# A change to a kernel

A Trainium2 kernel in raw Bass. Each change is traced through the code before it is run; then its result is given, and at the end why.

## The inputs

From the reference program:

~~~python
D_MODEL = 1024
BATCH = 1
SEQ = 512
DEPTH = 1
CHUNK = 64
BAND_CHUNKS = 9
ATTN_HEADS = 8
HEAD_DIM = 64
ATTN_WIDTH = ATTN_HEADS * HEAD_DIM
POOL_WINDOWS = (2, 4, 8, 16)
POOL_GROUPS = len(POOL_WINDOWS)
POOL_WIDTH = D_MODEL // 2
POOL_GROUP_DIM = POOL_WIDTH // POOL_GROUPS
MAX_REL_DIST = 256
N_REL = 2 * MAX_REL_DIST + 1
D_FF = 2816
CONV_WIDTH = 3
N_BRANCH = 2
IN_WIDTH = 3 * ATTN_WIDTH + POOL_WIDTH + N_BRANCH * D_MODEL
EPS = 1e-6
D_MIX = D_MODEL
GDN_HEADS = 4
GDN_DK = 128
GDN_DV = 128
GDN_CHUNK = 64
CONV_K = 4
A_LOG_MIN = 1.0
A_LOG_MAX = 8.0
DIFF_HEADS = 4
DIFF_D = 64
ROPE_THETA = 10000.0
Q_BLOCK = 128
LAMBDA_STD = 0.1
SUBLN_EPS = 1e-5
GDN_QK = GDN_HEADS * GDN_DK
GDN_V = GDN_HEADS * GDN_DV
DIFF_QK = DIFF_HEADS * 2 * DIFF_D
DIFF_V = DIFF_HEADS * 2 * DIFF_D
SPLIT_SIZES = (GDN_QK, GDN_QK, GDN_V, GDN_V, GDN_HEADS, GDN_HEADS,
               DIFF_QK, DIFF_QK, DIFF_V, DIFF_V)
D_IN_PROJ = sum(SPLIT_SIZES)
CONV_CH = 2 * GDN_QK + GDN_V
def setup_inputs(seed=0):
    out = dict(first_inputs(seed))
    for name, value in second_inputs(seed + 1).items():
        if name != "x":
            out[name + "_2"] = value
    return out
def setup_inputs(seed=0):
    import zlib
    import numpy as np
    out = dict(_drawn_inputs(seed))
    spreads = {}
    factors = {'b_gate': 8.0,
     'rel_bias': 4.597,
     'conv_b': 5.731,
     'w_norm_2': 5.555,
     'dt_bias_2': 8.0,
     'gdn_norm_w_2': 8.0,
     'q_norm_w_2': 8.0,
     'k_norm_w_2': 8.0,
     'lambda_q1_2': 6.196,
     'lambda_k1_2': 8.0,
     'subln_w_2': 8.0}
    for name, (base, spread) in spreads.items():
        noise = np.random.default_rng([zlib.crc32(name.encode()), seed]).standard_normal(out[name].shape)
        drawn = base * np.exp(spread * noise) if base else spread * noise
        out[name] = __import__('jax').numpy.asarray(drawn.astype(out[name].dtype))
    for name, factor in factors.items():
        out[name] = (out[name] * factor).astype(out[name].dtype)
    return out
~~~

## The kernel

This version passes the check below. Parts that the changes do not touch are left out, as marked.

~~~python
from contextlib import ExitStack
import concourse.bass as bass
from concourse import mybir
F32 = mybir.dt.float32
F32R = mybir.dt.float32r
ACT = mybir.ActivationFunctionType
ALU = mybir.AluOpType
AXX = mybir.AxisListType.X
P = 128
S = 512
D = 1024
KT = D // P
NT = S // P
# ... lines 14 to 16 left out
GH = 4
DFF = 2816
FT = DFF // P
EPS, SUB_EPS = 1e-6, 1e-5
# ... lines 21 to 24 left out
N_P1, N_MIX, N_WO, N_UP, N_DOWN, N_P2, N_OUT = 32, 8, 8, 2 * FT, 3 * 8, 32, 8
U_MIX = N_P1
U_WO = U_MIX + N_MIX
U_UP = U_WO + N_WO
U_DOWN = U_UP + N_UP
U_P2 = U_DOWN + N_DOWN
# ... lines 31 to 33 left out
G_WO = G_MIX + N_MIX
G_UP = G_WO + N_WO
G_DOWN = G_UP + N_UP
G_P2 = G_DOWN + KT
G_OUT = G_P2 + N_P2
RING = 4
AHEAD = 2
# ... lines 41 to 48 left out
(K_ID, K_UPPER, K_HALVES, K_SWAP, K_NEG_T, K_STRICT_T, K_LEVEL) = range(7)
BLK, N_LEVELS = 32, 7
N_MATS = K_LEVEL + 2
R_ALOG, R_DT, R_LAM = 0, GH, 2 * GH
# ... lines 53 to 60 stand in the diff
        self.place = {s: n + 1 for n, s in enumerate(steps)}
        self.per, self.n = len(steps), 0
    def at(self, turn, step):
        return self.sem, turn * self.per + self.place[step]
    def tick(self, turn, step):
        self.n += 1
        assert self.n == turn * self.per + self.place[step], (turn, step, self.n)
        return self.sem, 1
class Rounds:
    def __init__(self):
        self.chains, self.dense, self.owed, self.n = [], [], 0.0, 0
# ... lines 72 to 82 left out
        for chains in (self.taps, self.chains):
# ... lines 84 to 92 left out
def idle(n):
    for _ in range(n):
        yield
# ... lines 96 to 100 left out
def program(nc, ctx, x_in, w_units, w_ba, cols_in, mats_in, rope_in, rows_in, relb_in, window_in,
            wgrp_in, out):
    pe, dv, ac, gp, sp = nc.tensor, nc.vector, nc.scalar, nc.gpsimd, nc.sync
    place = [(nc.sbuf_base + 31) // 32 * 32]
    def sb(name, shape, dt=F32):
        t = nc.alloc_sbuf_tensor_at(name, shape, dt, offset=place[0])
        size = 4
        for n in shape[1:]:
            size *= n
        place[0] += (size + 31) // 32 * 32
        return t
# ... lines 112 to 119 left out
    ident = sb("ident", [P, P])
    ones = sb("ones", [P, 1])
# ... lines 122 to 124 left out
    sq = sb("sq", [P, 2, S])
    rstd = sb("rstd", [P, NT])
# ... lines 127 to 167 left out
    glog = sb("glog", [P, GH, NT])
    gcum = sb("gcum", [P, GH, NT])
    beta = sb("beta", [P, GH, NT])
    beta_eg = sb("beta_eg", [P, GH, NT])
# ... lines 172 to 189 left out
    EG = ssum
    Zr = sb("Zr", [P, 2, S])
# ... lines 192 to 198 stand in the diff
    r_o = sb("r_o", [P, 2, NT])
    nmax2 = sb("nmax2", [P, 8])
# ... lines 201 to 203 left out
    PS = ctx.enter_context(nc.psum_tensor("PS", [P, 8, S], F32))
    B_SCAN, B_S, B_PT, B_A = 2, (3, 4), 5, (6, 7)
    b6, b7 = PS[:, B_A[0], :], PS[:, B_A[1], :]
    def semaphore(name):
        return ctx.enter_context(nc.semaphore(name))
    def steps(name, names):
        return Steps(nc, ctx, name, names)
    landed = [semaphore(f"unit_landed{s}") for s in range(RING)]
    unit_rounded, unit_split = semaphore("unit_rounded"), semaphore("unit_split")
    unit_used = semaphore("unit_used")
    bank_read = [semaphore(f"bank{b}_read") for b in range(2)]
    UP_BANKS = (0, 1, 4, 5, 6, 7)
# ... lines 216 to 221 stand in the diff
        return bank_read[g % 2], g // 2 + 1
    small_loaded = semaphore("small_loaded")
# ... lines 224 to 267 left out
    gate_pe = steps("gate_tensor", ["rows", "turned", "sums"])
    gate_dv = steps("gate_vector", ["rows", "ba", "one", "beta", "y", "neg", "abs", "two", "soft",
                                    "rate", "glog", "gcum", "end", "beta_eg"])
    gate_ac = steps("gate_scalar", ["eb", "ey", "ln", "decays"])
    conv_ac = semaphore("conv_first_tap")
    conv_taps = [semaphore(f"conv{j}_taps") for j in range(3)]
# ... lines 274 to 283 stand in the diff
    decay_ac = steps("decays_scalar", ["eg", "dt"])
    prep_ac = steps("prep_scalar", ["silu", "sq", "strips", *(
# ... lines 286 to 288 left out
    pair_pe, pair_dv = steps("pair_norm_tensor", ["sums"]), steps("pair_norm_vector", ["ms", "q"])
# ... lines 290 to 307 left out
    onorm_dv = [steps(f"onorm{b}_vector", ["ms", "scaled", "out"]) for b in range(2)]
    onorm_ac = [steps(f"onorm{b}_scalar", ["sq"]) for b in range(2)]
# ... lines 310 to 313 left out
    def mat(k):
        return mats[:, k - 1, :]
    def tok(t):
        return slice(t * P, (t + 1) * P)
# ... lines 318 to 339 left out
    UNIT_PLACE = {n: j for j, n in enumerate(("c0", "c1", "c2", "z0", "z1", "Kr", "Qb", "v"))}
    def unit_steps(st, name, unit):
        for m, _ in enumerate(unit):
# ... lines 343 to 349 stand in the diff
    STAGES = [(0, None), (1, 0), (2, 1), (3, 2)]
    def second_block(rounds_of, first, chains_of, unit_of):
# ... lines 352 to 364 stand in the diff
            while st.chains:
                st(PACE_PREP[a])
            st.fill(1000)
    def tensor_program():
        parts = (lambda r: Hh[:, r, :], lambda r: Hl[:, r, :])
        def products(n, bank, rhs, ks, first=True, last=True, ready=None, done=True):
            s = n % RING
# ... lines 372 to 383 left out
        def group_begins(g):
            before = group_before(g)
            if before is not None:
                pe.wait_ge(*sum_read(before))
            return PS[:, bank_of[g], :]
        def unit(n, g, rhs=parts, ready=None):
            bank = group_begins(g)
# ... lines 391 to 398 left out
        def units_together(n0, g0, lags, turn, squares=None):
# ... lines 400 to 403 left out
            for m in range(KT + max(lags)):
# ... lines 405 to 417 left out
                if squares is not None and m < KT:
                    pe.wait_ge(*norm_sq.at(turn, m))
                    for t in range(NT):
                        ins = pe.matmul(PS[:, 3, t:t + 1], squares[:, m, tok(t)], ones[:],
# ... lines 422 to 425 left out
        def norm_columns(turn):
            pe.wait_ge(*norm_add.at(turn, ("add", KT - 1)))
            for t in range(NT):
                ins = pe.matmul(PS[:, 3, t:t + 1], ssum[:, tok(t)], ones[:], start=True, stop=True)
            ins.then_inc(*norm_pe.tick(turn, "cols"))
# ... lines 431 to 438 stand in the diff
            pe.wait_ge(square_done, (turn + 1) * KT)
            for t in range(NT):
                pe.matmul(PS[:, 3, t:t + 1], ssum[:, tok(t)], ones[:], start=True, stop=False)
                ins = pe.matmul(PS[:, 3, t:t + 1], sq[:, (KT - 1) % 2, tok(t)], ones[:],
                                start=False, stop=True)
# ... lines 444 to 451 stand in the diff
            st = Rounds()
            st.dense = [unit(n0 + 3 + j, n0 + 3 + j) for j in range(5)]
            if i == 0:
                units_together(0, 0, LAGS_START, 0)
# ... lines 456 to 459 left out
                pe.wait_ge(*sum_read(3))
# ... lines 461 to 465 left out
            pe.wait_ge(*sum_read(n0 + 2))
            for t in range(NT):
                ins = pe.transpose(PS[:, 4, tok(t)], V2[:, tok(t)], ident[:])
            ins.then_inc(*att_pe.tick(i, "vt"))
            pe.wait_ge(*sum_read(n0))
            pe.wait_ge(*sum_read(n0 + 1))
            for n in range(NT + 2):
# ... lines 473 to 482 left out
                if n >= 2:
                    c = n - 2
                    pe.wait_ge(*att_ac.at(i, ("turned", c, 1)))
                    if c == 0:
                        pe.wait_ge(*att_dv.at(i, "vt"))
# ... lines 488 to 497 left out
                if 1 <= n <= NT:
                    for a in range(2):
                        pe.wait_ge(*att_dv.at(i, ("scaled", n - 1, a)))
                        if n == 1 and a == 0:
                            pe.wait_ge(*att_dv.at(i, "vt"))
# ... lines 503 to 505 left out
                if n == NT:
                    pe.wait_ge(*sum_read(n0 + 3))
# ... lines 508 to 532 left out
        for j in range(N_MIX):
            n, g = U_MIX + j, G_MIX + j
            bank = group_begins(g)
            if j == 0:
                pe.wait_ge(*att_dv.at(PAIRS - 1, ("lo", NT - 1)))
            drain(products(n, bank, ao, [(k, k) for k in range(4)], done=False))
# ... lines 539 to 564 left out
        for k in range(KT):
            n, g = U_DOWN + 3 * k, G_DOWN + k
            bank = group_begins(g)
            for m, nk in enumerate((KT, KT, FT - 2 * KT)):
                drain(products(n + m, bank, a_parts, [(j, KT * m + j) for j in range(nk)],
                               first=m == 0, last=m == 2, ready=raised if k == 0 else None))
        post_norm(1)
        def gate_chain(st):
# ... lines 573 to 582 left out
            pe.wait_ge(*gate_dv.at(0, "rows"))
            for t in range(NT):
                ins = pe.transpose(PS[:, 5, 2 * GH * t:2 * GH * (t + 1)], gate_rows[:, tok(t)],
                                   ident[0:2 * GH, 0:2 * GH])
# ... lines 587 to 591 left out
            pe.wait_ge(consts_loaded, 48)
            pe.wait_ge(*gate_dv.at(0, "glog"))
            pe.matmul(PS[:, 4, 0:N16], mat(K_UPPER), flat(glog[:]), start=True, stop=True)
# ... lines 595 to 604 stand in the diff
                ins = pe.transpose(bank[:, tok(t)], src[:, tok(t)], ident[:])
            return ins
# ... lines 607 to 612 stand in the diff
                own = slice(t * BLK, (t + 1) * BLK)
                if lv < 5:
                    for n in range(P // BLK):
                        ins = pe.matmul(b6[strip(n), own], LmT[strip(n), P * (lv - 1) + t * BLK:
                                                               P * (lv - 1) + (t + 1) * BLK],
                                        Tc[strip(n), t, :], start=True, stop=True)
                elif lv == 5:
                    for n in (0, 2):
                        ins = pe.matmul(b6[strip(n + 1), own], tiles(LT[:])[strip(n), t, strip(n + 1)],
# ... lines 622 to 627 left out
        def inverse_t(lv):
            for t in range(NT):
# ... lines 630 to 634 left out
                elif lv == 5:
                    for n in (0, 2):
                        pe.matmul(b7[strip(n), own], Yc_[strip(n + 1), t, :], TcT[strip(n + 1), t, :],
                                  start=True, stop=True)
                    ins = pe.matmul(b7[strip(1), own], TcT[strip(1), t, :], Yc_[strip(1), t, :],
                                    start=True, stop=True)
                else:
                    ins = pe.matmul(b7[0:P // 2, 2 * t * BLK:2 * (t + 1) * BLK], Y6[P // 2:, t, :],
                                    tiles(TiT[:])[P // 2:, t, P // 2:], start=True, stop=True)
# ... lines 644 to 655 stand in the diff
            yield
# ... lines 657 to 667 stand in the diff
            turn_tiles(b7, CV).then_inc(*prep_pe.tick(i, "vt"))
# ... lines 669 to 680 stand in the diff
                pe.wait_ge(*prep_dv.at(i, ("t", lv - 1) if lv > 1 else "lm"))
                if lv == 1:
                    pe.wait_ge(*prep_ac.at(i, "strips"))
# ... lines 684 to 687 left out
                inverse_y(lv).then_inc(*prep_pe.tick(i, ("y", lv)))
                yield
                pe.wait_ge(*prep_ac.at(i, ("y", lv)))
                inverse_t(lv).then_inc(*prep_pe.tick(i, ("t", lv)))
                yield
                if lv == 1:
                    while st.scanning:
                        yield
                    turn_tiles(b6, CK).then_inc(*prep_pe.tick(i, "kt"))
                    pe.wait_ge(*prep_dv.at(i, ("t", lv)))
                    per_tile(b7, CK, CQ).then_inc(*prep_pe.tick(i, "qk"))
# ... lines 699 to 701 left out
            per_tile(b6, TiT, Vb).then_inc(*prep_pe.tick(i, "u"))
            per_tile(b7, Kb, TiT).then_inc(*prep_pe.tick(i, "w"))
            yield
# ... lines 705 to 719 stand in the diff
            yield
        def scan(st, i):
            bank = PS[:, B_SCAN, :]
# ... lines 723 to 725 left out
            for c in range(NT):
                own = tok(c)
# ... lines 728 to 742 left out
        def out_norm(i, o, branch, bank):
            yield from idle(6 if branch and i < GH - 1 else 4)
            pe.wait_ge(*onorm_dv[branch].at(i, "scaled"))
            turn_tiles(PS[:, bank, :], o).then_inc(*onorm_pe[branch].tick(i, "turned"))
            yield
        def diff(st, i):
# ... lines 749 to 758 left out
            pe.matmul(s1, mat(K_SWAP), Qs[:, i % 2, :], start=True, stop=True).then_inc(*diff_pe.tick(i, "qs"))
            pe.wait_ge(*sum_read(G_P2 + 8 * i + UNIT_PLACE["v"]))
            if i:
                pe.wait_ge(*onorm_dv[1].at(i - 1, "out"))
            turn_tiles(PS[:, B_PT, :], Vd).then_inc(*diff_pe.tick(i, "vt"))
# ... lines 764 to 766 left out
            pe.matmul(s0, mat(K_SWAP), Ks[:, i % 2, :], start=True, stop=True).then_inc(*diff_pe.tick(i, "ks"))
            yield from idle(4)
            for n in range(NT + 1):
                qt, q_ = NT - 1 - n, NT - n
                nk = (qt + 1) * P
                if n < NT:
                    for a in range(2):
# ... lines 774 to 776 left out
                        elif a == 0:
                            pe.wait_ge(*diff_gp.at(i, ("Kr", "sum")))
# ... lines 779 to 802 left out
        def unit_of(st, a, name):
            j = UNIT_PLACE[name]
            n, g = U_P2 + 8 * a + j, G_P2 + 8 * a + j
            yield from unit_steps(st, name, unit(n, g))
# ... lines 807 to 814 left out
        def projected(st, blocks_, n0, g0):
            for m, (k, r) in enumerate(blocks_):
# ... lines 817 to 819 left out
                bank = group_begins(g) if begin else PS[:, g % 2, :]
# ... lines 821 to 835 left out
        st = Rounds()
        st.chains = [split_outputs(st), scan(st, GH - 1), diff(st, GH - 1)]
        st.dense = [projected(st, OUT_EARLY, U_OUT, G_OUT)]
# ... lines 839 to 843 left out
    def vector_program():
        mult, add, sub = ALU.mult, ALU.add, ALU.subtract
        def split(n):
            if n >= N_UNITS:
                return
            s = n % RING
            dv.wait_ge(unit_rounded, n + 1)
            dv.tensor_tensor(Wl[:, s, :], raw[:, s, :], Wh[:, s, :].bitcast(F32),
                             sub).then_inc(unit_split, 1)
# ... lines 853 to 1013 left out
        for j in range(N_MIX):
# ... lines 1015 to 1023 left out
            dv.wait_ge(*sum_read(g))
            dv.tensor_tensor(tmp[:, b, :], tmp[:, b, :], sq[:, b, :],
                             add).then_inc(*mix_dv.tick(j, "sum"))
# ... lines 1027 to 1033 left out
        def taps(j):
            c, y = conv[:, j // 2 % 2, j % 2, :], tmp[:, j % 2, :]
            dv.wait_ge(up_first, j + 1)
            dv.scalar_tensor_tensor(out=c[:, 1:], in0=y[:, 0:S - 1], scalar=col(C_CONV + 4 * j + 1),
                                    in1=c[:, 1:], op0=mult, op1=add).then_inc(up_taps, 1)
            dv.wait_ge(up_taps, 2 * j + 1)
            dv.scalar_tensor_tensor(out=c[:, 2:], in0=y[:, 0:S - 2], scalar=col(C_CONV + 4 * j),
                                    in1=c[:, 2:], op0=mult, op1=add).then_inc(up_taps, 1)
# ... lines 1042 to 1067 left out
        split(U_UP + 4)
        split(U_UP + 5)
        norm_sums(1)
        norm_row(1)
        for j in range(N_UP):
            dv.wait_ge(unit_used, U_UP + j + 1)
# ... lines 1074 to 1080 stand in the diff
            yield
            dv.wait_ge(*gate_pe.at(0, "rows"))
            dv.tensor_copy(gate_rows, PS[0:2 * GH, 4, :]).then_inc(*gate_dv.tick(0, "rows"))
            yield
            yield
            dv.wait_ge(*gate_pe.at(0, "turned"))
            dv.tensor_tensor(ba[:], PS[:, 5, 0:2 * GH * NT].rearrange("p (t n) -> p n t", t=NT),
                             rstd[:].unsqueeze(1).to_broadcast([P, 2 * GH, NT]),
                             mult).then_inc(*gate_dv.tick(0, "ba"))
            yield
            dv.wait_ge(*gate_ac.at(0, "eb"))
            dv.tensor_scalar(sm[0], sm[0], 1.0, None, add).then_inc(*gate_dv.tick(0, "one"))
            dv.wait_ge(*gate_dv.at(0, "one"))
            dv.reciprocal(beta[:], sm[0]).then_inc(*gate_dv.tick(0, "beta"))
            dv.tensor_tensor(sm[1], ba[:, GH:2 * GH, :], over_cols(rows[:, R_DT:R_DT + GH], NT),
                             add).then_inc(*gate_dv.tick(0, "y"))
            dv.wait_ge(*gate_dv.at(0, "y"))
            dv.tensor_scalar(sm[2], sm[1], -1.0, None, mult).then_inc(*gate_dv.tick(0, "neg"))
            dv.wait_ge(*gate_dv.at(0, "neg"))
            dv.tensor_tensor(sm[2], sm[1], sm[2], ALU.max).then_inc(*gate_dv.tick(0, "abs"))
            dv.wait_ge(*gate_ac.at(0, "ey"))
            dv.tensor_scalar(sm[2], sm[2], 1.0, None, add).then_inc(*gate_dv.tick(0, "two"))
            yield
            dv.wait_ge(*gate_ac.at(0, "ln"))
            dv.scalar_tensor_tensor(out=small[:, 2, :], in0=small[:, 1, :], scalar=0.0,
                                    in1=small[:, 2, :], op0=ALU.max,
                                    op1=add).then_inc(*gate_dv.tick(0, "soft"))
            dv.wait_ge(*gate_dv.at(0, "soft"))
            dv.tensor_tensor(sm[2], sm[2], over_cols(rate[:], NT),
# ... lines 1110 to 1115 stand in the diff
            dv.wait_ge(*gate_pe.at(0, "sums"))
            dv.tensor_copy(flat(gcum[:]), PS[:, 4, 0:N16]).then_inc(*gate_dv.tick(0, "gcum"))
            dv.wait_ge(*gate_dv.at(0, "gcum"))
            dv.tensor_tensor(small[:, 0, :], PS[:, 4, N16:2 * N16], flat(gcum[:]),
                             sub).then_inc(*gate_dv.tick(0, "end"))
            dv.wait_ge(*gate_ac.at(0, "decays"))
# ... lines 1122 to 1132 stand in the diff
            dv.tensor_tensor(tiles(DT[:]), tiles(b6), over_cols(gcum[:, i, :]),
                             sub).then_inc(*prep_dv.tick(i, "d"))
            dv.wait_ge(*prep_pe.at(i, "b"))
            dv.tensor_tensor(tiles(Bm[:]), tiles(b7), over_tiles(mat(K_STRICT_T)),
                             mult).then_inc(*prep_dv.tick(i, "bm"))
            dv.wait_ge(*prep_dv.at(i, "d"))
            dv.tensor_tensor(tiles(DT[:]), tiles(DT[:]), over_tiles(mat(K_NEG_T)),
                             add).then_inc(*prep_dv.tick(i, "dt"))
            yield
            yield from idle(2)
            yield
# ... lines 1144 to 1150 stand in the diff
            dv.tensor_tensor(tiles(Vb[:]), tiles(b7), over_cols(beta[:, i, :]),
                             mult).then_inc(*prep_dv.tick(i, "vb"))
            yield
            dv.wait_ge(*prep_pe.at(i, "kr"))
            dv.tensor_tensor(CK, CK, b6, mult).then_inc(*prep_dv.tick(i, "kn"))
            yield
            yield
            dv.wait_ge(*prep_pe.at(i, "kk"))
            dv.tensor_tensor(LT[:], b7, DT[:], mult).then_inc(*prep_dv.tick(i, "lt0"))
            dv.wait_ge(*prep_dv.at(i, "lt0"))
            dv.tensor_tensor(LT[:], LT[:], Bm[:], mult).then_inc(*prep_dv.tick(i, "lt"))
            dv.wait_ge(*prep_dv.at(i, "lt"))
# ... lines 1163 to 1168 stand in the diff
                dv.wait_ge(*prep_ac.at(i - 1, "wide"))
            dv.tensor_tensor(TcT, LTc, over_chunks(mat(K_LEVEL + 1)[:, 0:BLK]),
                             mult).then_inc(*prep_dv.tick(i, "m0"))
            dv.wait_ge(*prep_dv.at(i, "m0"))
            dv.tensor_tensor(TcT, over_chunks(mat(K_LEVEL + 1)[:, BLK:2 * BLK]), TcT,
                             sub).then_inc(*prep_dv.tick(i, "tt"))
            dv.wait_ge(*prep_dv.at(i, "tt"))
            dv.transpose(flat(Tc), flat(TcT)).then_inc(*prep_dv.tick(i, "ti"))
            dv.tensor_tensor(
                LmT[:].rearrange("p (l t n) -> p l t n", l=4, t=NT),
                LTc.unsqueeze(1).to_broadcast([P, 4, NT, BLK]),
                mat(K_LEVEL).rearrange("p (l n) -> p l n", l=4).unsqueeze(2).to_broadcast(
                    [P, 4, NT, BLK]), mult).then_inc(*prep_dv.tick(i, "lm"))
            yield
            for lv in levels:
                yield
                dv.wait_ge(*prep_pe.at(i, ("t", lv)))
                if lv < 5:
                    dv.tensor_tensor(flat(TcT), flat(TcT), b7[:, 0:P],
                                     sub).then_inc(*prep_dv.tick(i, ("tt", lv)))
                    dv.wait_ge(*prep_dv.at(i, ("tt", lv)))
# ... lines 1190 to 1208 left out
                if lv == 1:
# ... lines 1210 to 1213 left out
                    dv.wait_ge(*prep_pe.at(i, "kt"))
# ... lines 1215 to 1217 left out
                    dv.wait_ge(*prep_pe.at(i, "qk"))
                    dv.tensor_tensor(AT[:], b7, DT[:], mult).then_inc(*prep_dv.tick(i, "at"))
# ... lines 1220 to 1241 left out
        def scan(st, i):
            bank = PS[:, B_SCAN, :]
# ... lines 1244 to 1266 left out
            dv.tensor_scalar(r, r, 1.0 / P, eps, mult, add).then_inc(*own.tick(i, "ms"))
# ... lines 1268 to 1278 left out
        def diff(st, i):
# ... lines 1280 to 1290 left out
            dv.tensor_tensor(tmp[:, 1, :], s0, rope[:, 1, :], mult).then_inc(*diff_dv.tick(i, "kr"))
            yield
            yield
            for n in range(NT + 1):
# ... lines 1295 to 1311 left out
                if n < NT:
# ... lines 1313 to 1323 left out
                    dv.scalar_tensor_tensor(
                        out=Wd[:, 0:nk], in0=P2[:, 1, 0:nk], scalar=neg_r[:, b:b + 1],
                        in1=P2[:, 0, 0:nk], op0=mult,
                        op1=add).then_inc(*diff_dv.tick(i, ("w", n)))
# ... lines 1328 to 1330 left out
        def conv_taps_of(a, j):
            c, y = C3[:, j, :], Yc[:, j % 2, :]
            for m, n in enumerate((2, 1, 0)):
# ... lines 1334 to 1337 left out
                dv.scalar_tensor_tensor(
                    out=c[:, 3 - n:], in0=y[:, 0:S - 3 + n],
                    scalar=col(C_CONV2 + a * 12 + 4 * j + n), in1=c[:, 3 - n:], op0=mult,
                    op1=add).then_inc(conv_taps[j], 1)
                yield
        def read_of(st, a, name):
            g = G_P2 + 8 * a + UNIT_PLACE[name]
            def conv_read():
                j = int(name[1])
                if j == 2:
                    for chain in st.taps[:1]:
                        drain(chain)
                    dv.wait_ge(conv_taps[0], 3 * (a + 1))
                elif a:
                    dv.wait_ge(*qk_ac.at(a - 1, ("Qb", "Kr")[j]))
                read_scaled(Yc[:, j % 2, :], g)
                st.taps.append(conv_taps_of(a, j))
            def z_read():
                if a:
                    dv.wait_ge(z_silu, a)
                read_scaled(Zr[:, int(name[1]), :], g)
            def qk_read():
                dv.wait_ge(conv_taps[2 if name == "Qb" else 1], 3 * (a + 1))
                read_scaled(Yc[:, 0 if name == "Qb" else 1, :], g)
            def v_read():
                if a:
                    dv.wait_ge(*diff_pe.at(a - 1, "vt"))
                read_scaled(Vd[:], g)
            return {"c": conv_read, "z": z_read, "K": qk_read, "Q": qk_read, "v": v_read}[name[0]]
        def unit_of(st, a, name):
            n = U_P2 + 8 * a + UNIT_PLACE[name]
            yield from unit_steps(st, name, unit(n, read_of(st, a, name)))
        def chains_of(st, a, b):
# ... lines 1371 to 1378 stand in the diff
        def rounds_of(a, b):
            st = Rounds()
# ... lines 1381 to 1383 left out
        read_of(first_rounds, 0, "c0")()
        read_of(first_rounds, 0, "c1")()
        second_block(rounds_of, gate_chain, chains_of, unit_of)
# ... lines 1387 to 1397 left out
        def projected(st, blocks_, n0, g0):
            done = len([m for m in range(len(OUT_EARLY)) if last_ends(OUT_EARLY, m)[0]
                        and not last_ends(OUT_EARLY, m)[1]]) if n0 > U_OUT else 0
            for m, (k, r) in enumerate(blocks_):
# ... lines 1402 to 1407 left out
                if end:
# ... lines 1409 to 1413 left out
                    dv.tensor_tensor(X[:, k, :], X[:, k, :], PS[:, g % 2, :],
                                     add).then_inc(bank_read[g % 2], 1)
                yield
        st = Rounds()
        st.chains = [split_outputs(st), scan(st, GH - 1), diff(st, GH - 1)]
        st.dense = [projected(st, OUT_EARLY, U_OUT, G_OUT)]
# ... lines 1420 to 1426 left out
    def scalar_program():
        def round_unit(n):
            if n >= N_UNITS:
                return
            s = n % RING
            ac.wait_ge(landed[s], 16 * (n // RING + 1))
            if n >= RING:
                ac.wait_ge(unit_used, n - RING + 1)
            ac.activation(Wh[:, s, :], raw[:, s, :], ACT.Copy).then_inc(unit_rounded, 1)
# ... lines 1436 to 1530 left out
        for j in range(N_MIX):
            for n in (j, 8 + j):
                if j < 2 and n == j:
                    ac.wait_ge(*sum_read(N_P1 - 1 - j))
# ... lines 1535 to 1541 left out
        def squares(turn, k, n, M, c):
            bank, base = PS[:, bank_of[(G_DOWN if turn else G_WO) + k], :], turn * KT
# ... lines 1544 to 1546 left out
            ac.activation(sq[:, k % 2, :], bank, ACT.Square).then_inc(square_done, 1)
            ac.activation(M[:, k, :], bank, ACT.Copy, scale=col(c + k)).then_inc(bank_read[k % 2], 1)
# ... lines 1549 to 1554 left out
        def first_tap(j):
            p = j // 2
            ac.wait_ge(*sum_read(G_UP + j))
# ... lines 1558 to 1573 left out
        round_unit(U_UP + 5)
        for j in range(N_UP):
            if j >= 2:
                round_unit(U_UP + j + RING)
            behind(j)
            first_tap(j)
        for j in range(N_UP, N_UP + 2):
            behind(j)
        for k in range(KT):
# ... lines 1583 to 1588 stand in the diff
            ac.wait_ge(*gate_dv.at(0, "ba"))
            ac.activation(sm[0], ba[:, 0:GH, :], ACT.Exp,
                          scale=-1.0).then_inc(*gate_ac.tick(0, "eb"))
            ac.wait_ge(*gate_dv.at(0, "abs"))
            ac.activation(sm[2], sm[2], ACT.Exp, scale=-1.0).then_inc(*gate_ac.tick(0, "ey"))
# ... lines 1594 to 1599 stand in the diff
            ac.activation(flat(to_end[:]), small[:, 0, :], ACT.Exp)
            ac.activation(flat(chunk_decay[:]), PS[:, 4, N16:2 * N16], ACT.Exp)
            ac.activation(small[:, 1, :], flat(gcum[:]),
                          ACT.Exp).then_inc(*gate_ac.tick(0, "decays"))
        def silu_gates(i):
            ac.wait_ge(*sum_read(G_P2 + 8 * i + UNIT_PLACE["z0"]))
            ac.wait_ge(*sum_read(G_P2 + 8 * i + UNIT_PLACE["z1"]))
# ... lines 1607 to 1610 left out
        def prep(st, i):
            def decays():
# ... lines 1613 to 1615 left out
                ac.activation(EG[:], b6, ACT.Exp).then_inc(*decay_ac.tick(i, "eg"))
# ... lines 1617 to 1619 left out
            def keys_and_queries():
# ... lines 1621 to 1625 left out
                if i:
                    ac.wait_ge(*pair_pe.at(i - 1, "sums"))
                for j, c in enumerate((CQ, CK)):
                    ins = ac.activation(sq[:, j, :], c, ACT.Square)
                ins.then_inc(*prep_ac.tick(i, "sq"))
# ... lines 1631 to 1642 left out
            ac.wait_ge(*prep_dv.at(i, "lt"))
            ac.activation(LTc[strip(2)], diagonal(LT[:], 2), ACT.Copy)
            ac.activation(LTc[strip(3)], diagonal(LT[:], 3),
                          ACT.Copy).then_inc(*prep_ac.tick(i, "strips"))
            yield from idle(2 + (i in (0, GH - 1)))
            for lv in levels:
                ac.wait_ge(*prep_pe.at(i, ("y", lv)))
# ... lines 1650 to 1654 left out
                if lv == 5:
                    ac.wait_ge(*prep_dv.at(i, ("tt", 4)))
# ... lines 1657 to 1681 left out
        def out_norm(i, o, spare, branch, ready):
# ... lines 1683 to 1686 left out
            ins.then_inc(*onorm_ac[branch].tick(i, "sq"))
            yield from idle(5)
        def diff(st, i):
            yield
            ac.wait_ge(*diff_pe.at(i, "vt"))
            ac.activation(Vdt[:], PS[:, B_PT, :], ACT.Copy).then_inc(*diff_ac.tick(i, "vt"))
            yield
            yield from idle(4)
            for n in range(NT + 1):
# ... lines 1696 to 1698 left out
                if n:
# ... lines 1700 to 1702 left out
                    else:
                        ac.wait_ge(*diff_gp.at(i, ("Kr", "sum")))
# ... lines 1705 to 1725 left out
        def read_of(st, a, name):
            g = G_P2 + 8 * a + UNIT_PLACE[name]
            def first_tap_of():
                j = int(name[1])
                ac.wait_ge(*sum_read(g))
                if a:
                    ac.wait_ge(*prep_pe.at(a - 1, "qk"))
                    ac.wait_ge(*prep_gp.at(a - 1, "qg"))
                ac.activation(C3[:, j, :], Yc[:, j % 2, :], ACT.Identity, bias=0.0,
                              scale=col(C_CONV2 + a * 12 + 4 * j + 3)).then_inc(conv_ac, 1)
            def weighted():
                dst, j, c = (Qs, 0, C_QNORM) if name == "Qb" else (Ks, 1, C_KNORM)
# ... lines 1738 to 1744 stand in the diff
        def unit_of(st, a, name):
            n = U_P2 + 8 * a + UNIT_PLACE[name]
            yield from unit_steps(st, name, unit(n, read_of(st, a, name)))
        def chains_of(st, a, b):
# ... lines 1749 to 1756 stand in the diff
        def split_output(m):
            r = OUT_ORDER[m]
# ... lines 1759 to 1768 left out
        def projected(st, blocks_, n0, g0, final=False):
            for m, (k, r) in enumerate(blocks_):
# ... lines 1771 to 1775 left out
                if final and last_ends(blocks_, m)[0]:
                    ac.wait_ge(*sum_read(g))
                    ac.dma_start(out[:, k, :], X[:, k, :]).then_inc(stored, 16)
                yield
        st = Rounds()
        silu_gates(GH - 1)
        st.chains = [split_outputs(st), scan(st, GH - 1), diff(st, GH - 1)]
        st.dense = [projected(st, OUT_EARLY, U_OUT, G_OUT)]
# ... lines 1784 to 1791 left out
    def gpsimd_program():
        mult, add, power = ALU.mult, ALU.add, ALU.pow
        def norm_factors(turn):
            gp.wait_ge(*norm_dv.at(turn, "ms"))
            gp.tensor_tensor(rstd[:], rstd[:], half[:, 0:NT],
                             power).then_inc(*norm_gp.tick(turn, "rstd"))
        def squares_added(turn):
# ... lines 1799 to 1804 left out
            for k in range(KT - 1):
                gp.wait_ge(square_done, turn * KT + k + 1)
                gp.wait_ge(square_added, base + k + 1)
                gp.tensor_tensor(ssum[:], ssum[:], sq[:, k % 2, :], add).then_inc(square_added, 1)
        def post_norm(turn):
            gp.wait_ge(*post_dv.at(turn, "ms"))
            gp.tensor_tensor(rstd[:], rstd[:], half[:, 0:NT],
                             power).then_inc(*post_gp.tick(turn, "rstd"))
# ... lines 1813 to 1825 left out
        gp.wait_ge(unit_used, U_P2)
# ... lines 1827 to 1833 left out
        def gate_chain(st):
            yield from idle(7)
        def prep(st, i):
            if i == 0:
                gp.wait_ge(consts_loaded, 48)
            yield from idle(3)
            yield from idle(2)
            yield from idle(4)
# ... lines 1842 to 1850 stand in the diff
            if i:
                gp.wait_ge(*scan_pe.at(i - 1, ("o", NT - 1)))
            gp.tensor_tensor(QG[:], CQ, EG[:], mult).then_inc(*prep_gp.tick(i, "qg"))
            yield from idle(10)
            yield
        def pair_norms(st, i):
            while st.qk_round is None or st.scoring:
                yield
            yield from idle(2)
            yield from idle(2)
            gp.wait_ge(*pair_dv.at(i, "ms"))
# ... lines 1862 to 1868 left out
        def out_norm(i, branch):
# ... lines 1870 to 1872 left out
            gp.wait_ge(*onorm_dv[branch].at(i, "ms"))
            gp.tensor_tensor(r, r, half[:, 0:NT], power).then_inc(*onorm_gp[branch].tick(i, "r"))
            yield from idle(3)
        def diff(st, i):
            yield from idle(2)
            for name, x, t, turned, scaled in (("Qb", Qs, 0, "qs", "qr"), ("Kr", Ks, 1, "ks", "kr")):
# ... lines 1879 to 1885 left out
                gp.tensor_tensor(x, x, tmp[:, t, :],
                                 add).then_inc(*diff_gp.tick(i, (name, "sum")))
# ... lines 1888 to 1891 left out
        def unit_of(st, a, name):
            yield from unit_steps(st, name, idle(KT + 1))
# ... lines 1894 to 1897 left out
        st = Rounds()
        st.chains = [idle(3), scan(st, GH - 1), diff(st, GH - 1)]
# ... lines 1900 to 2009 left out
~~~

## The check

Each version is built for the chip and then run in the instruction-level simulator with its race detector on. The run must end, and the outputs must be finite and agree with the reference within bounds. A version can fail by a data race, a semaphore race, a deadlock, NaN or inf, wrong values, a read of memory that it has not written, or a refusal by the build. The simulator fills memory that was never written with NaN and refuses most reads of bytes that still belong to an earlier tile.

## Change 1, to the kernel above

~~~diff
--- before.py
+++ after.py
@@ -53,8 +53,8 @@
 N_ROWS = R_LAM + 4 * HD
 OUT_EARLY = [(k, r) for k in range(KT) for r in range(2 * GH) if r % GH < GH - 1]
 OUT_LATE = [(k, r) for k in range(KT) for r in (GH - 1, 2 * GH - 1)]
-PACE_SCALARS, PACE_END = 3, 1.5
-PACE_SCORES, PACE_PREP = (None, 1.9, 1.9, 1.25), (1.5, 1.7, 1.7, 0.8)
+PACE_GATES, PACE_END = (2, 1, 3, 4, 5, 5, 2, 1), 1.5
+PACE_SCORES, PACE_PREP = (None, 1.9, 1.9, 1.25), (1.15, 1.7, 1.7, 0.8)
 class Steps:
     def __init__(self, nc, ctx, name, steps):
         self.sem = ctx.enter_context(nc.semaphore(name))
@@ -192,7 +192,6 @@
     Zs = sb("Zs", [P, 2, S])
     P2 = sb("P2", [P, 2, S])
     St = sb("St", [P, P])
-    gs = sb("gs", [P, 2, NT])
     rqk = sb("rqk", [P, 2 * NT])
     rq_scan = sb("rq_scan", [P, NT])
     rqk_b = sb("rqk_b", [P, 2, NT, 2])
@@ -216,6 +215,7 @@
     bank_of = {g: g % 2 for g in range(G_OUT + 2 * KT)}
     bank_of.update({2: 6, 3: 7})
     bank_of.update({G_UP + j: UP_BANKS[j % 6] for j in range(N_UP)})
+    bank_of[G_P2 + 2] = 6
     def group_before(g):
         return max((n for n in range(g) if bank_of[n] == bank_of[g]), default=None)
     def sum_read(g):
@@ -274,10 +274,10 @@
     z_silu = semaphore("z_silu")
     qk_ac = steps("qk_scalar", ["Kr", "Qb"])
     levels = range(1, N_LEVELS)
-    prep_pe = steps("prep_tensor", ["g", "b", "sums", "vt", "kr", "kk", *(
+    prep_pe = steps("prep_tensor", ["g", "b", "sums", "vt", "kr", "kk", "q_sums", *(
         x for lv in levels for x in (("y", lv), ("t", lv), *(("kt", "qk") if lv == 1 else ()))), "u", "w"])
-    prep_dv = steps("prep_vector", ["gs", "d", "bm", "dt", "ms", "vb", "kn", "lt0", "lt", "strips",
-                                    "m0", "tt", "ti", "lm", *(
+    prep_dv = steps("prep_vector", ["d", "bm", "dt", "ms", "vb", "kn", "lt0", "lt", "strips",
+                                    "q_ms", "m0", "tt", "ti", "lm", *(
         x for lv in levels for x in (*((("tt", lv),) if lv < 5 else ()), ("t", lv),
                                      *(("t64",) if lv == 4 else ()),
                                      *(("kd", "at", "rq") if lv == 1 else ()))), "wt"])
@@ -343,7 +343,7 @@
             if m == KT and name == "Qb":
                 st.qk_round = st.n
             yield
-    LAGS_START, LAGS_UP, LAGS_LAST = (0, 4, 5), (0, 0, 1, 1), (0, 0)
+    LAGS_START, LAGS_UP, LAGS_LAST = (0, 4, 5), (0, 0, 1, 1), (0, 0, 1)
     def last_ends(blocks_, m):
         end = m + 1 == len(blocks_) or blocks_[m + 1][0] != blocks_[m][0]
         return end, end and m % KT == KT - 1
@@ -352,13 +352,13 @@
         for a, b in STAGES:
             st = rounds_of(a, b)
             st.scanning = st.scoring = b is not None
-            st.dense = [unit_of(st, a, n) for n in ("c2", "z0", "z1", "Kr", "Qb", "v")[a > 0:]]
+            st.dense = [unit_of(st, a, n) for n in ("z0", "z1", "Kr", "Qb", "v")]
             if a + 1 < GH:
                 st.dense += [unit_of(st, a + 1, n) for n in ("c0", "c1", "c2")]
             if b is None:
                 st.chains.append(first(st))
-                while st.chains:
-                    st(PACE_SCALARS)
+                for pace in PACE_GATES:
+                    st(pace)
             st.chains = chains_of(st, a, b)
             while st.scoring:
                 st(PACE_SCORES[a])
@@ -431,8 +431,7 @@
         def norm_row(turn):
             pe.wait_ge(*norm_gp.at(turn, "rstd"))
             for t in range(NT):
-                ins = pe.matmul(PS[:, 2, tok(t)], rstd[:, t:t + 1].to_broadcast([P, P]), ident[:],
-                                start=True, stop=True)
+                ins = pe.transpose(PS[:, 2, tok(t)], rstd[:, t:t + 1].to_broadcast([P, P]), ident[:])
             ins.then_inc(*norm_pe.tick(turn, "bcast"))
         def post_norm(turn):
             pe.wait_ge(square_added, (turn + 1) * KT)
@@ -444,8 +443,7 @@
             ins.then_inc(*post_pe.tick(turn, "cols"))
             pe.wait_ge(*post_gp.at(turn, "rstd"))
             for t in range(NT):
-                ins = pe.matmul(PS[:, 2, tok(t)], rstd[:, t:t + 1].to_broadcast([P, P]), ident[:],
-                                start=True, stop=True)
+                ins = pe.transpose(PS[:, 2, tok(t)], rstd[:, t:t + 1].to_broadcast([P, P]), ident[:])
             ins.then_inc(*post_pe.tick(turn, "bcast"))
         def attention(i):
             n0 = N_P1 // PAIRS * i
@@ -595,10 +593,9 @@
             pe.matmul(PS[:, 4, N16:2 * N16], ones[:].to_broadcast([P, P]), flat(glog[:]),
                       start=True, stop=True).then_inc(*gate_pe.tick(0, "sums"))
             yield
-        def row_of(bank, scalars, rhs):
+        def row_of(bank, columns):
             for t in range(NT):
-                ins = pe.matmul(bank[:, tok(t)], scalars[:, t:t + 1].to_broadcast([P, P]), rhs,
-                                start=True, stop=True)
+                ins = pe.transpose(bank[:, tok(t)], columns[:, t:t + 1].to_broadcast([P, P]), ident[:])
             return ins
         def turn_tiles(bank, src):
             for t in range(NT):
@@ -607,6 +604,10 @@
         def per_tile(bank, lhs, rhs):
             for t in range(NT):
                 ins = pe.matmul(bank[:, tok(t)], lhs[:, tok(t)], rhs[:, tok(t)], start=True, stop=True)
+            return ins
+        def columns_of(bank, j):
+            for t in range(NT):
+                ins = pe.matmul(bank[:, t:t + 1], sq[:, j, tok(t)], ones[:], start=True, stop=True)
             return ins
         def inverse_y(lv):
             for t in range(NT):
@@ -644,12 +645,14 @@
             return ins
         def prep(st, i):
             yield
-            pe.wait_ge(*prep_dv.at(i, "gs"))
+            pe.wait_ge(*gate_dv.at(0, "beta_eg"))
             if i:
                 pe.wait_ge(*prep_ac.at(i - 1, "u"))
                 pe.wait_ge(*prep_dv.at(i - 1, "wt"))
-            row_of(b6, gs[:, 0, :], mat(K_UPPER)).then_inc(*prep_pe.tick(i, "g"))
-            row_of(b7, gs[:, 1, :], ident[:]).then_inc(*prep_pe.tick(i, "b"))
+            else:
+                pe.wait_ge(*sum_read(G_P2 + 2))
+            row_of(b6, gcum[:, i, :]).then_inc(*prep_pe.tick(i, "g"))
+            row_of(b7, beta[:, i, :]).then_inc(*prep_pe.tick(i, "b"))
             yield
             yield
             yield from idle(2)
@@ -657,11 +660,7 @@
             yield
             pe.wait_ge(*prep_ac.at(i, "sq"))
             pe.wait_ge(*prep_dv.at(i, "bm"))
-            for j in range(2):
-                for t in range(NT):
-                    ins = pe.matmul(b7[:, NT * j + t:NT * j + t + 1], sq[:, 1 - j, tok(t)], ones[:],
-                                    start=True, stop=True)
-            ins.then_inc(*prep_pe.tick(i, "sums"))
+            columns_of(b7, 1).then_inc(*prep_pe.tick(i, "sums"))
             yield
             yield
             pe.wait_ge(*prep_dv.at(i, "ms"))
@@ -669,12 +668,13 @@
             yield
             pe.wait_ge(*prep_gp.at(i, "rk"))
             pe.wait_ge(*decay_ac.at(i, "dt"))
-            row_of(b6, rqk[:, 0:NT], ident[:]).then_inc(*prep_pe.tick(i, "kr"))
+            row_of(b6, rqk[:, 0:NT]).then_inc(*prep_pe.tick(i, "kr"))
             yield
             yield
             pe.wait_ge(*prep_dv.at(i, "kn"))
             per_tile(b7, CK, CK).then_inc(*prep_pe.tick(i, "kk"))
             yield
+            columns_of(b6, 0).then_inc(*prep_pe.tick(i, "q_sums"))
             yield
             yield from idle(1 + (i in (0, GH - 1)))
             for lv in levels:
@@ -705,15 +705,16 @@
         def pair_norms(st, i):
             while st.qk_round is None or st.scoring:
                 yield
-            yield from idle(2)
             bank = PS[:, B_S[0], :]
-            pe.wait_ge(*qk_ac.at(i, "Qb"))
             if i:
                 pe.wait_ge(*diff_ac.at(i - 1, ("p", NT - 1, 1)))
-            for j in range(2):
+            for j, name in ((1, "Kr"), (0, "Qb")):
+                pe.wait_ge(*qk_ac.at(i, name))
                 for t in range(NT):
                     ins = pe.matmul(bank[:, 8 * j + 2 * t:8 * j + 2 * t + 2], sq[:, j, tok(t)],
                                     mat(K_HALVES)[:, 0:P:HD], start=True, stop=True)
+                if name == "Kr":
+                    yield from idle(2)
             ins.then_inc(*pair_pe.tick(i, "sums"))
             yield
             yield
@@ -1074,7 +1075,7 @@
             raised(j, U_UP + j + RING if j >= 2 else None)()
         for j in range(N_UP, N_UP + 3):
             behind(j)
-        for n in range(U_DOWN + RING, U_DOWN + N_DOWN + AHEAD):
+        for n in range(U_DOWN + RING, U_P2 + 3):
             split(n)
         post_norm(1)
         def gate_chain(st):
@@ -1110,6 +1111,7 @@
                              mult).then_inc(*gate_dv.tick(0, "rate"))
             dv.wait_ge(*gate_dv.at(0, "rate"))
             dv.tensor_scalar(glog[:], sm[2], -1.0, None, mult).then_inc(*gate_dv.tick(0, "glog"))
+            read_of(st, 0, "c2")()
             yield
             dv.wait_ge(consts_loaded, 48)
             yield
@@ -1122,11 +1124,6 @@
             dv.tensor_tensor(flat(beta_eg[:]), flat(beta[:]), small[:, 1, :],
                              mult).then_inc(*gate_dv.tick(0, "beta_eg"))
         def prep(st, i):
-            dv.wait_ge(*gate_dv.at(0, "beta_eg"))
-            if i:
-                dv.wait_ge(*prep_pe.at(i - 1, "w"))
-            dv.tensor_copy(gs[:, 0, :], glog[:, i, :])
-            dv.tensor_copy(gs[:, 1, :], beta[:, i, :]).then_inc(*prep_dv.tick(i, "gs"))
             yield
             yield
             dv.wait_ge(*prep_pe.at(i, "g"))
@@ -1144,7 +1141,7 @@
             yield
             yield
             dv.wait_ge(*prep_pe.at(i, "sums"))
-            dv.tensor_scalar(rqk[:], b7[:, 0:2 * NT], EPS, None, add).then_inc(*prep_dv.tick(i, "ms"))
+            dv.tensor_scalar(rqk[:, 0:NT], b7[:, 0:NT], EPS, None, add).then_inc(*prep_dv.tick(i, "ms"))
             yield
             yield
             dv.wait_ge(*prep_pe.at(i, "vt"))
@@ -1163,6 +1160,8 @@
             dv.tensor_copy(LTc[strip(0)], diagonal(LT[:], 0))
             dv.tensor_copy(LTc[strip(1)], diagonal(LT[:], 1)).then_inc(*prep_dv.tick(i, "strips"))
             yield
+            dv.wait_ge(*prep_pe.at(i, "q_sums"))
+            dv.tensor_scalar(rqk[:, NT:], b6[:, 0:NT], EPS, None, add).then_inc(*prep_dv.tick(i, "q_ms"))
             dv.wait_ge(*prep_dv.at(i, "strips"))
             dv.wait_ge(*prep_ac.at(i, "strips"))
             if i:
@@ -1371,8 +1370,8 @@
             own = [pair_norms(st, a), prep(st, a)]
             return ([scan(st, b), diff(st, b)] if b is not None else []) + own
         post_tiles(M2, 1, C_NORM2)
-        split(U_P2 + 2)
         split(U_P2 + 3)
+        split(U_P2 + 4)
         norm_sums(2)
         norm_row(2)
         left_taps = []
@@ -1583,6 +1582,8 @@
             for m in range(3):
                 if 3 * k + m + AHEAD >= RING:
                     round_unit(U_DOWN + 3 * k + m + AHEAD)
+            if k == KT - 1:
+                round_unit(U_P2 + 2)
             squares(1, k, U_DOWN + 3 * k + 2, M2, C_FFNPOST)
         def gate_chain(st):
             yield from idle(4)
@@ -1594,6 +1595,7 @@
             yield
             ac.wait_ge(*gate_dv.at(0, "two"))
             ac.activation(sm[2], sm[2], ACT.Ln).then_inc(*gate_ac.tick(0, "ln"))
+            read_of(st, 0, "c2")()
             yield
             yield
             ac.wait_ge(*gate_dv.at(0, "end"))
@@ -1738,7 +1740,7 @@
                 ac.wait_ge(*sum_read(g))
                 if a > 1:
                     ac.wait_ge(*diff_pe.at(a - 2, ("s", NT - 1, 1)))
-                ac.wait_ge(*prep_pe.at(a, "sums"))
+                ac.wait_ge(*prep_pe.at(a, "sums" if name == "Kr" else "q_sums"))
                 ac.activation(dst[:, a % 2, :], Yc[:, j, :], ACT.Copy, scale=col(c))
                 ac.activation(sq[:, j, :], Yc[:, j, :], ACT.Square).then_inc(*qk_ac.tick(a, name))
             return {"c": first_tap_of, "K": weighted, "Q": weighted}.get(name[0])
@@ -1749,8 +1751,8 @@
             own = [pair_norms(st, a), prep(st, a)]
             return ([scan(st, b), diff(st, b)] if b is not None else []) + own
         post_tiles(1, C_NORM2)
-        round_unit(U_P2 + 2)
         round_unit(U_P2 + 3)
+        round_unit(U_P2 + 4)
         read_of(None, 0, "c0")()
         read_of(None, 0, "c1")()
         second_block(lambda a, b: Rounds(), gate_chain, chains_of, unit_of)
@@ -1842,9 +1844,10 @@
             gp.wait_ge(*prep_dv.at(i, "ms"))
             gp.tensor_tensor(rqk[:, 0:NT], rqk[:, 0:NT], half[:, 0:NT],
                              power).then_inc(*prep_gp.tick(i, "rk"))
+            yield from idle(8)
+            gp.wait_ge(*prep_dv.at(i, "q_ms"))
             gp.tensor_tensor(rqk[:, NT:], rqk[:, NT:], half[:, 0:NT],
                              power).then_inc(*prep_gp.tick(i, "rq"))
-            yield from idle(8)
             while st.scanning:
                 yield
             gp.wait_ge(*prep_pe.at(i, "qk"))
~~~

### Trace

1. The hunks in order.
 - Pace constants: PACE_GATES replaces PACE_SCALARS; PACE_PREP[0] goes from 1.5 to 1.15.
 - SBUF tensor `gs` is deleted.
 - Group G_P2+2 moves to PSUM bank 6.
 - Steps: PE gains `q_sums`; DVE loses `gs` and gains `q_ms`.
 - LAGS_LAST gets a third unit, and `c2` leaves the dense list of stage 0.
 - Gate rounds become exactly eight.
 - The row broadcasts of norm, post_norm and `row_of` become transposes.
 - `columns_of` is new.
 - PE prep: new first waits; sums in b7 for keys only; `q_sums` in b6.
 - `pair_norms` takes Kr, then Qb.
 - DVE/ACT: split and round of U_P2+2 come earlier and +4 is added; the c2 read enters the gate chain; `ms` is narrower and `q_ms` is new.
 - ACT `weighted` waits on `q_sums` for Qb. Pool `rq` moves behind idle(8).

2. Transposes. The old `matmul(out, column broadcast, ident)` gives out[i,j] = column[j]. A transpose of the same [128,128] broadcast gives in[j,i] = column[j]. The Trainium skill's TensorE page defines transpose as in.T @ identity, and its PSUM page has a transpose write the input dtype uncast: fp32 into fp32. It overwrites, as start=True did. The values are equal.

3. Decay row. The old row is sum over k of glog[k] times K_UPPER[k,j]. The gate chain computes `matmul(PS[:,4,0:N16], mat(K_UPPER), flat(glog))`, the same sum, and copies it to `gcum`. `gcum[:, i, :]` is [P,NT], so `columns[:, t:t+1]` is legal. PE waits for `gate_dv ... "beta_eg"`, a later tick than `gcum` and `beta`, so both are written before the read.

4. Did the deleted DVE wait on `prep_pe.at(i - 1, "w")` guard anything else? The next DVE write in prep i is DT, behind `prep_pe.at(i, "g")`. That value of the same semaphore includes the tick of w(i-1). The deleted wait on beta_eg also reaches DVE through the same PE tick. No `gs` user remains in the printed lines.

5. Sums. ACT writes sq[:,0]=CQ squares and sq[:,1]=CK squares. `columns_of(b7, 1)` gives keys, columns 0:4, into rqk[:,0:4]. `columns_of(b6, 0)` gives queries into rqk[:,4:8]. The old code put sq[:,1-j] at NT*j, the same placement. b6 held the kr row; its DVE reader `kn` is awaited before kk, and q_sums follows on PE. `inverse_y(1)` writes b6 next, behind `prep_dv "lm"`, which ticks after `q_ms`. The bank is ordered both ways.

6. Tick order. PE: kk, q_sums, y1. DVE: strips, q_ms, m0, tt, ti, lm. Pool: rk, rq, qg. All match the lists, so the asserts in `tick` hold. Pool `rq` waits for q_ms before reading.

7. Overwrites of sq. Kr writes sq[:,1] behind `sums`; Qb writes sq[:,0] behind `q_sums`. `pair_norms` reads j=1 after Kr and j=0 after Qb, into columns 8:16 and 0:8 of bank 3, each matmul its own group. The single tick follows the last matmul. The wait on `diff_ac ("p", NT-1, 1)` still comes first. Correct data.

8. c2 in bank 6. UP_BANKS[4]=6, and 40 % 6 = 4, so `group_before(G_P2+2)` is G_UP+40; its read is awaited. G_P2+4 now has G_P2 before it on bank 0, also awaited. Prep 0 writes b6 behind `sum_read(G_P2 + 2)`, and later preps behind u and wt of i-1. The body of `read_scaled`, which must use `bank_of`, is left out; banks 6 and 7 already held groups 2 and 3.

9. Can z1 (G_P2+4) meet the wait for c2's read? Both increment bank_read of one parity. DVE gate rounds: R1 yield; R2 rows; R3 yield; R4 ba; R5 one to two; R6 glog, then c2; R7 consts; R8 sums to beta_eg. Dense steps after each round: 2, 3, 6, 10, 15, 20, 22, 23. At nine steps a unit z0 is read at step 9 and z1 at step 18, inside R6. The printed head `for chains in (self.taps, self.chains)` fits chains running before dense work, but the remainder of Rounds is left out. With chains first, c2 precedes z1. DVE is one queue, so its increments then stand in order.

10. Eight rounds suffice: DVE ends in R8; ACT has idle(4), R5 exps, R6 ln and c2 tap, R7, R8 decays; Pool has idle(7). The ACT tap waits for DVE's c2 read, which DVE issues after `ln` is available; ACT issues ln first. No circle there.

11. Weight ring of four. ACT rounds U_P2+2 behind unit_used U_P2-1, which PE reaches during the last down group. Rounding +4 needs unit_used U_P2+1, i.e. c0 finished, whose inputs come from `post_tiles` issued earlier on both engines. Without the dense c2 unit, z0 is first and would handle +5 given lookahead 2, so +4 must already be split: it is. The three-unit call takes its length from `lags`.

12. Does the earlier Kr read deadlock ACT? Kr ends at dense step 27; 23 are done, so at 1.15 it comes about R4 of prep. ACT then waits for `prep_pe "sums"`, which PE issues in R8 after ACT's own `sq`. If ACT's `sq` stood later than R4 in its queue, that would be a circle. ACT's order of `decays` and `keys_and_queries` is left out (1631 to 1642), as is the exact step cost of a unit. The printed lines do not decide it; this stays a risk.

13. Qb ends at step 36, about R12, and waits for q_sums, PE R14. PE between needs `kn` (DVE R12 chains) and Kr (already on ACT). `pair_norms` starts in R13 with Kr, idles two, and waits Qb in R15, after q_sums in R14. The split by name and the idle(2) keep PE from waiting on Qb before issuing q_sums. It closes for these counts.

14. Pool `rq`: rk in R10, q_ms on DVE in R15, rq in R18, before the scanning loop. In stage 0 no scan or diff chain stands before it; later the keyed DVE work appears to follow the scan. No printed circle.

15. Weighing. No data or value fault is found. The riskiest new access is the transpose into b6 over c2's sum, closed by `pe.wait_ge(*sum_read(G_P2 + 2))`. The remaining doubt is a circle in issue order on ACT at Kr, which would show as a deadlock. The forecast is that it passes.

Verdict before the run: it passes the check (chance of passing: 66 in 100).

### Result

The version passed the check. It also gave the right result on a Trainium2 chip.

## Why change 1 passed

A near version deadlocked:

~~~text
DeadlockException: Deadlock detected!
simulate(): machine quiescent with 15 timeline(s) still parked — deadlock:
  Core 0: PE is stuck at I-8138 (EventSemaphore, just before kernel.py:598): gate_vector (Sem151) is 11 and must be >= 14. Everything found on this core that adds to it has run; DVE I-3469 (TensorScalarPtr, kernel.py:1114) is the last in program order.
  Core 0: SP is stuck at I-
~~~

From that version to this one:

~~~diff
--- before.py
+++ after.py
@@ -54,5 +54,5 @@
 OUT_EARLY = [(k, r) for k in range(KT) for r in range(2 * GH) if r % GH < GH - 1]
 OUT_LATE = [(k, r) for k in range(KT) for r in (GH - 1, 2 * GH - 1)]
-PACE_GATES, PACE_END = (2, 1, 3, 4, 5, 5, 2), 1.5
+PACE_GATES, PACE_END = (2, 1, 3, 4, 5, 5, 2, 1), 1.5
 PACE_SCORES, PACE_PREP = (None, 1.9, 1.9, 1.25), (1.15, 1.7, 1.7, 0.8)
 class Steps:
@@ -1085,5 +1085,4 @@
             yield
             yield
-            read_of(st, 0, "c2")()
             dv.wait_ge(*gate_pe.at(0, "turned"))
             dv.tensor_tensor(ba[:], PS[:, 5, 0:2 * GH * NT].rearrange("p (t n) -> p n t", t=NT),
@@ -1113,4 +1112,5 @@
             dv.wait_ge(*gate_dv.at(0, "rate"))
             dv.tensor_scalar(glog[:], sm[2], -1.0, None, mult).then_inc(*gate_dv.tick(0, "glog"))
+            read_of(st, 0, "c2")()
             yield
             dv.wait_ge(consts_loaded, 48)
@@ -1587,7 +1587,5 @@
             squares(1, k, U_DOWN + 3 * k + 2, M2, C_FFNPOST)
         def gate_chain(st):
-            yield from idle(3)
-            read_of(st, 0, "c2")()
-            yield
+            yield from idle(4)
             ac.wait_ge(*gate_dv.at(0, "ba"))
             ac.activation(sm[0], ba[:, 0:GH, :], ACT.Exp,
@@ -1598,4 +1596,5 @@
             ac.wait_ge(*gate_dv.at(0, "two"))
             ac.activation(sm[2], sm[2], ACT.Ln).then_inc(*gate_ac.tick(0, "ln"))
+            read_of(st, 0, "c2")()
             yield
             yield
~~~

The easiest break is the fixed round count. The old loop `while st.chains:` ran until every gate chain had ended. The new one, `for pace in PACE_GATES:`, runs a set number of rounds, after which `st.chains = chains_of(st, a, b)` discards any unfinished generator. This rule comes from the code.

On DVE, `gate_chain` has seven yields, so eight segments: round 2 `rows`, round 4 `ba`, round 5 `one` to `abs` and `two`, round 6 `soft` to `glog`, round 7 the `consts_loaded` wait, round 8 `gcum`, `end` and `beta_eg`. On ACT, `decays` also falls in round 8. PE's first prep needs `gate_dv.at(0, "beta_eg")`, value 14. The eight entries `(2, 1, 3, 4, 5, 5, 2, 1)` reach it.

The near version had seven entries. Its message fits exactly: `gate_vector` stood at 11, the place of `glog`; PE needed 14; and I-3469 was the last instruction in program order that adds to it. The final DVE segment had never been emitted. The moved `c2` reads leave the number of segments unchanged.

The early `c2` sum is kept safe by bank 6, and prep 0 waits on `sum_read(G_P2 + 2)` before overwriting it.

The trace in hindsight. The forecast was right. Step 10 decided it: eight rounds suffice, with DVE and ACT both ending in R8. It did not add that `chains_of` would discard an unfinished chain, which is what the near run shows. 

Step 12 left open whether ACT issues `sq` before the `Kr` read; the pass settles that no deadlock follows in this version. Step 9 rested on the left-out body of `Rounds` for chains running before dense work, and step 8 on the left-out `read_scaled`. The pass shows no failure from either, without printing those lines.

To carry over. When a loop that runs generators to exhaustion becomes a fixed list of rounds and the chain list is then replaced, count each engine's segments against the list's length and check that the last tick another engine awaits is still emitted.
